# A change to a kernel

A Trainium2 kernel in raw Bass. Each change is traced through the code before it is run; then its result is given, and at the end why.

## The inputs

From the reference program:

~~~python
D_MODEL = 1024
BATCH = 1
SEQ = 1024
DEPTH = 1
DEC_BATCH = 1
DEC_SEQ = 1024
PAST_LEN = 128
D_MIX = D_MODEL
HEAD_DIM = 64
N_Q_HEADS = 8
N_KV_HEADS = 2
D_ATT = N_Q_HEADS * HEAD_DIM
D_KV = N_KV_HEADS * HEAD_DIM
D_LRU = D_MIX - D_ATT
N_LRU_BLOCKS = 8
LRU_BLOCK = D_LRU // N_LRU_BLOCKS
CONV_W = 4
CONV_PAD_LEFT = 2
LRU_C = 8.0
D_IN = D_ATT + 2 * D_KV + 2 * D_LRU
SPLITS = (D_ATT, D_ATT + D_KV, D_ATT + 2 * D_KV, D_ATT + 2 * D_KV + D_LRU)
GRID_W = 64
ROPE_THETA = 10000.0
ROPE_FREQS = HEAD_DIM // 4
Q_BLOCK = 128
N_EXPERTS = 64
TOP_K = 6
N_GROUPS = 8
TOPK_GROUPS = 4
D_EXPERT = 256
D_SHARED = 256
ROUTED_SCALE = 2.5
MOE_BLOCK = 128
N_MOD = 6
EPS = 1e-6
DN_ALPHA = (2.0 * DEPTH) ** 0.25
DN_BETA = (8.0 * DEPTH) ** -0.25
kernel_name = 'hybrid_rglru_gqa_moe_encoder'
~~~

The reference program's inputs, by name, type and shape:

~~~text
x_prompt: float32 [1, 1024, 1024]
x_sample: float32 [1, 1024, 1024]
c_prompt: float32 [1, 1024]
c_sample: float32 [1, 1024]
w_ada: float32 [1, 1024, 6144]
b_ada: float32 [1, 6144]
w_in: float32 [1, 1024, 1792]
q_norm_g: float32 [1, 64]
k_norm_g: float32 [1, 64]
conv_w: float32 [1, 4, 512]
conv_b: float32 [1, 512]
lru_wa: float32 [1, 2, 8, 64, 64]
lru_ba: float32 [1, 2, 512]
lru_wx: float32 [1, 2, 8, 64, 64]
lru_bx: float32 [1, 2, 512]
lru_lambda: float32 [1, 2, 512]
attn_out_g: float32 [1, 512]
lru_out_g: float32 [1, 512]
w_out: float32 [1, 1024, 1024]
ln1_g: float32 [1, 1024]
ln1_b: float32 [1, 1024]
w_router: float32 [1, 1024, 64]
router_bias: float32 [1, 64]
w_exp_in: float32 [1, 64, 1024, 512]
w_exp_out: float32 [1, 64, 256, 1024]
w_sh_in: float32 [1, 1024, 512]
w_sh_out: float32 [1, 256, 1024]
ln2_g: float32 [1, 1024]
ln2_b: float32 [1, 1024]
~~~

## The kernel

This version passes the check below. Parts that the changes do not touch are left out, as marked.

~~~python
from contextlib import ExitStack
import numpy as np
import concourse.bass as bass
from concourse import mybir
F32 = mybir.dt.float32
I32 = mybir.dt.int32
U32 = mybir.dt.uint32
ALU = mybir.AluOpType
ACT = mybir.ActivationFunctionType
AX = mybir.AxisListType
P = 128
D = 1024
KD = D // P
NB = 2
SEQ = 1024
T = NB * SEQ
NT = T // P
HD = 64
NQ = 8
NKV = 2
NH = NQ + NKV
# ... lines 22 to 32 left out
N_EXP = 64
TOP_K = 6
N_GRP = 8
TOP_GRP = 4
D_E = 256
# ... lines 38 to 43 stand in the diff
    eng.sem_inc(sem, 1)
class Chain:
    def __init__(self, eng, sem, trip=0, per=0, base=0):
        self.eng, self.sem, self.trip, self.per, self.base, self.n = eng, sem, trip, per, base, 0
# ... lines 48 to 53 left out
def front(nc, a, keep, hr, qx, cst, mod_d, lru_d, list_d, acc_d, u2_d, apart):
# ... lines 55 to 62 left out
    with ExitStack() as ctx:
        sb = lambda n, s, d=F32: ctx.enter_context(nc.sbuf_tensor("fr_" + n, s, d))
        ps = lambda n, s: ctx.enter_context(nc.psum_tensor("fr_" + n, s, F32))
        sem = lambda n: used.append(nc.alloc_semaphore("fr_" + n)) or used[-1]
# ... lines 67 to 69 left out
        xg = sb("xg", [P, 4, D])
# ... lines 71 to 84 left out
        half = sb("half", [P, NH])
# ... lines 86 to 97 left out
        pG = ps("pG", [P, 2, 512])
        t1, t2 = t12[:, 0, :], t12[:, 1, :]
        ident = cst[:, 0, :]
# ... lines 101 to 138 left out
        TURNED = {0: (1, 0, 4), 1: (1, 4, 8), SLOTS - 4: (2, 0, 4), SLOTS - 3: (2, 4, 8), SLOTS: (3, 0, 4), SLOTS + 1: (3, 4, 8)}
        turn_use, rot_use, uses = {}, {}, 0
# ... lines 141 to 647 left out
def attention(nc, hr, mod_d, lru_d, w_out, chan_gain, qx, keep, lruT, shared, apart):
    qT, kT, v = keep
    wo, cg, cst, grow, mrow, rms = shared
    GQ = NQ // NKV
# ... lines 652 to 655 left out
    with ExitStack() as ctx:
        sb = lambda n, s, d=F32: ctx.enter_context(nc.sbuf_tensor(n, s, d))
        ps = lambda n, s: ctx.enter_context(nc.psum_tensor(n, s, F32))
        sem = lambda n: used.append(nc.alloc_semaphore("at_" + n)) or used[-1]
# ... lines 660 to 674 left out
        pB = ps("at_pB", [P, 512])
# ... lines 676 to 829 left out
        def _(pe):
            ident, ones = cst[:, 0, :], cst[:, 2, :]
            def scores(n):
# ... lines 833 to 838 left out
                for h in range(2):
                    rows = slice(h * HD, (h + 1) * HD)
# ... lines 841 to 879 left out
            for n in range(END):
# ... lines 881 to 892 left out
                t = is_tile(n, 16)
                if t is not None:
# ... lines 895 to 901 stand in the diff
    S = 32
    wi, wo, g2, xg, raw, gidx, w_in, gathered, raw_in = left
    w_exp_in, w_exp_out = weights
# ... lines 905 to 931 stand in the diff
            sp.dma_start(wi[:, r, :, :], src_in).then_inc(w_in[r], 16)
            sp.dma_start(wo[:, r, :, :], src_out).then_inc(w_in[r], 16)
        for r in range(RING):
            if r:
                load(r, w_exp_in[r].rearrange("(k p) f -> p k f", p=P), w_exp_out[r].rearrange("(c p) d -> p c d", p=P))
                sp.wait_ge(w_in[r - 1], 32)
            sp.sem_inc(w_ready, 1)
        with sp.Fori(1, N_EXP // RING) as q:
            for r in range(RING):
                done = sp.value_load(count_d[:, bass.ds(q * RING + (r + 1), 1)], min_val=0, max_val=MAXB)
                sp.wait_ge(y_mm, done + 1)
                load(r, w_exp_in[bass.ds(q * RING + r, 1)].rearrange("a (k p) f -> p (a k) f", p=P),
                     w_exp_out[bass.ds(q * RING + r, 1)].rearrange("a (c p) d -> p (a c) d", p=P))
                sp.wait_ge(w_in[(r - 1) % RING], q * 32 + 32)
                sp.sem_inc(w_ready, 1)
        sp.wait_ge(w_in[RING - 1], (N_EXP // RING + 1) * 32)
        sp.sem_inc(w_ready, 1)
    def gpsimd_part(pool):
        def places(b, u):
            if not isinstance(b, int) or b >= 2:
                pool.wait_ge(x_turned, b - 1)
            nc.gpsimd.tensor_copy(gidx[:, u, :], quarter[:, bass.ds(b, 1), :].rearrange("p a g -> p (a g)")).then_inc(gidx_ready, 1)
        def gather(b, u):
            pool.wait_ge(gidx_ready, b + 1)
            passed(pool, apart)
            for g in range(4):
                nc.gpsimd.indirect_dma_start(xg[:, u, g, :], None, u2_q, bass.IndirectOffsetOnAxis(ap=gidx[:, u, g:g + 1].bitcast(U32), axis=0)).then_inc(gathered[u], 16)
        pool.wait_ge(quarter_ready, 1)
# ... lines 960 to 966 stand in the diff
            gather(b, b - 2)
        for s in range(len(z_stored)):
            pool.wait_ge(z_stored[s], 16 * ((NT - 1 - s) // len(z_stored) + 1))
# ... lines 970 to 987 stand in the diff
                add(t * 2 + u, u, True)
        for j in range(4):
            add(n * 2 + j, j % 2, False, j == 3)
    def scalar_part(act):
        def silu(b):
            act.wait_ge(h_mm, b + 2)
# ... lines 994 to 1024 stand in the diff
            dve.wait_ge(h_mm, b)
            nc.vector.transpose(xT[:, u, :, :].rearrange("p k (g j) -> p g k j", g=4), xg[:, u, :, :].rearrange("p g (k i) -> p g k i", i=S)).then_inc(x_turned, 1)
# ... lines 1027 to 1039 stand in the diff
        dve.wait_ge(tables_out, 32)
        n = pairs(dve)
        def result(b, u):
            dve.wait_ge(y_ready, b + 1)
            nc.vector.scalar_tensor_tensor(G, g2[:, 1, :], second[:, bass.ds(b, 1)], g2[:, 0, :], ALU.mult, ALU.add).then_inc(gate_ready, 1)
# ... lines 1045 to 1054 left out
        last = (n + 1) * 2
        gate(last + 1)
        result(last, 0)
        result(last + 1, 1)
    def tensor_part(pe):
        pe.sem_inc(h_mm, 1)
# ... lines 1061 to 1103 stand in the diff
        pe.reg_mov(there, expert_of(1))
# ... lines 1105 to 1115 stand in the diff
                b = t * 2 + u
                first(b + 1, 1 - u, kept(there))
                later = expert_of(b + 2)
                second(b)
                pe.reg_mov(here, kept(there))
                pe.reg_mov(there, later)
        last = (n + 1) * 2
        first(last + 1, 1, kept(there))
        second(last)
        pe.reg_mov(here, kept(there))
# ... lines 1126 to 1132 stand in the diff
    z = ring[:].rearrange("p r k f -> p (r k f)").rearrange("p (t d) -> p t d", d=D)
    junk = xt[:, 0:2, :]
    nmu, sqs, ve, rstd = [small[:, k * NT:(k + 1) * NT] for k in range(4)]
    st, mv = small[:, 64:76].rearrange("p (a s) -> p a s", a=2), small[:, 76:78]
    ln_in, mean_ready, squared, var_ready, rstd_ready, centred, done, stored, steps = (
        sem("ln_in"), sem("mean_ready"), sem("squared"), sem("var_ready"), sem("rstd_ready"), sem("centred"), sem("done"),
        sem("stored"), sem("steps"))
# ... lines 1140 to 1153 stand in the diff
            sp.dma_start(y_d[t * P:(t + 1) * P, :], z[:, t, :]).then_inc(stored, 16)
        sp.wait_ge(stored, 16 * NT)
    def gpsimd_part(pool):
        for t in range(NT):
# ... lines 1158 to 1164 stand in the diff
            act.wait_ge(loaded[t], 16)
            if n:
                act.wait_ge(mean_ready, n)
            nc.scalar.activation(junk[:, 0, :], z[:, t, :], ACT.Copy, scale=-1.0 / D, accum_out=nmu[:, t:t + 1]).then_inc(mean_ready, 1)
# ... lines 1169 to 1181 left out
    def vector_part(dve):
        step = Chain(dve, steps)
# ... lines 1184 to 1199 left out
        for t in range(NT):
# ... lines 1201 to 1208 left out
            nc.vector.scalar_tensor_tensor(z[:, t, :], z[:, t, :], rstd[:, t:t + 1], ln[:, 1, :], ALU.mult, ALU.add).then_inc(done, 1)
    return sync_part, gpsimd_part, scalar_part, vector_part
def mixing(nc, x, mod_d, w_out, weights, shared, keep, qx, lruT, u2_d, route, left, exp_weights, result, apart):
    wo, cg, cst, grow, mrow, rms = shared
    w_router, w_sh_in, w_sh_out, router_bias, ln1_rows, iota_d, token, quad_d = weights
    list_d, acc_d, count_d, block_d = route
    first_w, second_w, gates, xg, raw, gidx, w_in_exp, gathered, raw_in = left
    GQ = NQ // NKV
    NX = 3
    FC = D_E // P
    KT = NT // NB
    LATE = NT - 4
    with ExitStack() as ctx:
        sb = lambda n, s, d=F32: ctx.enter_context(nc.sbuf_tensor(n, s, d))
        ps = lambda n, s: ctx.enter_context(nc.psum_tensor(n, s, F32))
        sem = lambda n: ctx.enter_context(nc.semaphore("mx_" + n))
        wsi, wso = sb("mx_wsi", [P, KD, 2 * D_E + N_EXP]), sb("mx_wso", [P, NB, D_E // P, D])
        rb, ln, iota, tokf = sb("mx_rb", [P, N_EXP]), sb("mx_ln", [P, 2, D]), sb("mx_iota", [P, N_EXP]), sb("mx_tokf", [P, 1])
        attT, stg, ut = keep[0], keep[1][:].rearrange("p b g t -> p b (g t)"), keep[2][:].rearrange("p (s n) d -> p s (n d)", s=2)
        xt = sb("mx_x", [P, NX, D])
        uT_last = qx[:].rearrange("p a i t -> p (a i) t")
        sl = sb("mx_silu", [P, D_E])
        hg = sb("mx_h", [P, D_E])
        hT = sb("mx_hT", [P, FC, P])
        g2 = sb("mx_g2", [P, D])
        half = sb("mx_half", [P, 2 * NT])
# ... lines 1235 to 1237 left out
        sm = sb("mx_sm", [P, 8])
        ez = sb("mx_ez", [P, 2, N_EXP])
        sg = sb("mx_sg", [P, N_EXP])
# ... lines 1241 to 1249 left out
        oh = sb("mx_oh", [P, TOP_K, N_EXP])
        junk = sb("mx_junk", [P, 2, TOP_K, N_EXP])
        wk = sb("mx_wk", [P, 8])
        rk = sb("mx_rk", [P, N_EXP])
        rkk = sb("mx_rkk", [P, 8])
        slots = sb("mx_slots", [P, 2, TOP_K], I32)
# ... lines 1256 to 1262 stand in the diff
        pA = ps("mx_pA", [P, 2, 512])
        pU = ps("mx_pU", [P, 2, 512])
        pH = ps("mx_pH", [P, 512])
        pB = ps("mx_pB", [P, 512])
        late_cols = lambda i, a: lruT[:, :, (2 * (i - 1 - LATE) + a) * P:(2 * (i - 1 - LATE) + a + 1) * P]
        uT = lambda i, k: late_cols(i, k // 4)[:, k % 4, :] if LATE < i < NT else uT_last[:, k, :]
        rows = lambda i: xt[:, i % NX, :] if i < NT - 1 else g2[:]
        in_ln = lambda k: ln[:, 0, k * D_E:(k + 1) * D_E]
        silu_of = lambda i: in_ln(i - NT + 2) if NT - 2 <= i < NT else sl[:]
# ... lines 1272 to 1278 stand in the diff
        once, x_in, stg_in, wo_folded = sem("once"), [sem(f"x_in{s}") for s in range(NX)], [sem("stg_in0"), sem("stg_in1")], sem("wo_folded")
        grow_in, tokf_in, ln_in, w_in, r_in = sem("grow_in"), sem("tokf_in"), sem("ln_in"), sem("w_in"), sem("r_in")
        pl_mm, pa_mm, l_added, a_added = sem("pl_mm"), sem("pa_mm"), sem("l_added"), sem("a_added")
        var1, rstd1, x1_ready, z_stored, var2, rstd2, u2_ready, u2_stored = (
            sem("var1"), sem("rstd1"), sem("x1_ready"), [sem(f"z_stored{s}") for s in range(NX)], sem("var2"), sem("rstd2"), sem("u2_ready"),
            [sem("u2_stored0"), sem("u2_stored1")])
        up_mm, ut_mm, ut_copied, h_mm, silu_ready, h_ready, ht_mm, ht_copied = (sem("up_mm"), sem("ut_mm"), sem("ut_copied"), sem("h_mm"), sem("silu_ready"), sem("h_ready"),
                                                                        sem("ht_mm"), sem("ht_copied"))
        log_mm, ez_ready, y_mm, z_ready, g2_in, wso_folded = sem("log_mm"), sem("ez_ready"), sem("y_mm"), sem("z_ready"), sem("g2_in"), sem("wso_folded")
        m_ready, rank_mm, slots_ready, listed = sem("m_ready"), sem("rank_mm"), sem("slots_ready"), [sem("listed0"), sem("listed1")]
        count_mm, tables_ready, tables_out, steps, tok0_ready = sem("count_mm"), sem("tables_ready"), sem("tables_out"), sem("dve_steps"), sem("tok0_ready")
# ... lines 1290 to 1298 stand in the diff
            def load_x(t):
                if t == NT - 1:
                    sp.wait_ge(wso_folded, NB * FC)
                elif t >= NX:
                    sp.wait_ge(z_stored[t % NX], 16 * (t // NX))
# ... lines 1304 to 1327 left out
            for i in range(NT):
# ... lines 1329 to 1343 left out
                if i == KT:
                    for b in range(NB):
                        sp.dma_start(gates[:, b, :], gate2(b)).then_inc(gate_in, 16)
            sp.wait_ge(pl_mm, NT)
            sp.wait_ge(pa_mm, NT)
            sp.dma_start(first_w[:, 0, :, :], exp_weights[0][0].rearrange("(k p) f -> p k f", p=P)).then_inc(w_in_exp[0], 16)
            sp.dma_start(second_w[:, 0, :, :], exp_weights[1][0].rearrange("(c p) d -> p c d", p=P)).then_inc(w_in_exp[0], 16)
            for r in range(2):
                sp.wait_ge(listed[r], 16 * TOP_K * NT // 2)
            for q in range(4):
# ... lines 1354 to 1360 stand in the diff
            sp.wait_ge(tables_out, 32)
            exp_sync(sp)
            out_sync(sp)
        @block.gpsimd
        def _(pool):
# ... lines 1366 to 1370 left out
            for i in range(NT + 2):
# ... lines 1372 to 1376 left out
                if i >= 2:
# ... lines 1378 to 1380 left out
                    for k in range(TOP_K):
                        nc.gpsimd.indirect_dma_start(list_d, bass.IndirectOffsetOnAxis(ap=slots[:, r, k:k + 1].bitcast(U32), axis=0),
                                                     entry[:, r, k, :], None).then_inc(listed[r], 16)
            for r in range(2):
# ... lines 1385 to 1392 stand in the diff
            pool.wait_ge(gidx_ready, 1)
            passed(pool, apart)
            for g in range(4):
                nc.gpsimd.indirect_dma_start(xg[:, 0, g, :], None, u2_d.rearrange("t (a f) -> (t a) f", a=4),
                                             bass.IndirectOffsetOnAxis(ap=gidx[:, 0, g:g + 1].bitcast(U32), axis=0)).then_inc(gathered[0], 16)
# ... lines 1398 to 1400 left out
        def _(act):
# ... lines 1402 to 1415 left out
            def silu(i):
                act.wait_ge(h_mm, i)
                if i == NT - 2:
                    act.wait_ge(x1_ready, NT)
                elif i == NT:
                    act.wait_ge(h_ready, LATE + 1)
                elif 1 < i < NT - 2:
                    act.wait_ge(h_ready, i - 1)
                nc.scalar.activation(silu_of(i), bank_of(i)[:, N_EXP:FIRST] if i <= LATE else bank_of(i)[:, 0:D_E], ACT.Silu).then_inc(silu_ready, 1)
# ... lines 1425 to 1459 left out
        def _(dve):
# ... lines 1461 to 1565 left out
            def ranks(i):
# ... lines 1567 to 1573 left out
                if i >= 2:
                    dve.wait_ge(listed[r], 16 * TOP_K * (i // 2))
                step(nc.vector.tensor_copy(entry[:, r, :, 1].bitcast(F32), wk[:, 0:TOP_K]))
                step(nc.vector.tensor_copy(entry[:, r, :, 0], tokf[:].to_broadcast([P, TOP_K])))
                step(nc.vector.tensor_scalar(tokf[:], tokf[:], float(P), None, ALU.add))
# ... lines 1579 to 1610 stand in the diff
                dve.wait_ge(ids_in, 64)
                nc.vector.tensor_scalar(gidx[:, 0, :], ids[:], 4.0, quad[:], ALU.mult, ALU.add).then_inc(gidx_ready, 1)
# ... lines 1613 to 1648 left out
        def _(pe):
            ident, tri, ones = cst[:, 0, :], cst[:, 1, :], cst[:, 2, :]
# ... lines 1651 to 1717 left out
            def rank(i, read):
# ... lines 1719 to 1723 left out
                nc.tensor.matmul(pB[:, RNK:RNK + N_EXP], tri, M[:], start=True, stop=False)
                nc.tensor.matmul(pB[:, RNK:RNK + N_EXP], ones, Msum[:], start=False, stop=True).then_inc(rank_mm, 1)
# ... lines 1726 to 1732 stand in the diff
                if i:
                    pe.wait_ge(a_added, i)
# ... lines 1735 to 1780 left out
            exp_pe(pe)
def program(nc, a, scratch, y_d):
    mod_d = scratch("s_mod", (NB, N_MOD * D), F32)
# ... lines 1784 to 1790 stand in the diff
        sb = lambda n, s, d=F32: ctx.enter_context(nc.sbuf_tensor(n, s, d))
        keep = qT, kT, v = (sb("qT", [P, NQ // NKV, T]), sb("kT", [P, NB, NKV, SEQ // 2]), sb("v", [P, NT, NKV * HD]))
        qx, cst = sb("qx", [P, 2, NQ // NKV, P]), sb("mx_cst", [P, 3, P])
# ... lines 1794 to 1796 left out
        part = lambda k, inner: ring[:, 2 * k:2 * k + 2, :, :].rearrange("p a k f -> p (a k f)").rearrange("p (w f) -> p w f", w=inner)
        wo = part(0, 2).rearrange("p w (i d) -> p w i d", d=D)
        lruT = part(1, KL)
        cg, grow, mrow, rms = (sb("mx_cg", [P, 2, NQ // NKV]), sb("mx_grow", [P, D]), sb("mx_mrow", [P, NB, 2, D]), sb("mx_rms", [P, 2 * NT]))
        attention(nc, hr, mod_d, lru_d, a["w_out"], a["chan_gain"], qx, keep, lruT, (wo, cg, cst, grow, mrow, rms), apart)
# ... lines 1802 to 1808 stand in the diff
        left = (first_w, second_w, gates, xg, raw, gidx, w_in, gathered, raw_in)
        weights = (a["w_exp_in"], a["w_exp_out"])
        mixing(nc, a["x"], mod_d, a["w_out"], rows, (wo, cg, cst, grow, mrow, rms), keep, qx, lruT, u2_d, (list_d, acc_d, count_d, block_d), left, weights, (a["ln2"], y_d), apart)
    shared.close()
def rope_tables():
    t = np.arange(SEQ)
# ... lines 1815 to 1819 left out
def layout(i):
    w = {k: np.asarray(v)[0] for k, v in i.items() if not k.startswith(("x_", "c_"))}
    G = NQ // NKV
# ... lines 1823 to 1859 left out
~~~

## The check

Each version is built for the chip and then run in the instruction-level simulator with its race detector on. The run must end, and the outputs must be finite and agree with the reference within bounds. A version can fail by a data race, a semaphore race, a deadlock, NaN or inf, wrong values, a read of memory that it has not written, or a refusal by the build. The simulator fills memory that was never written with NaN and refuses most reads of bytes that still belong to an earlier tile.

## Change 1, to the kernel above

~~~diff
--- before.py
+++ after.py
@@ -38,6 +38,8 @@
 ROUTED_SCALE = 2.5
 GRID_W = 64
 RING = 4
+HALVES = 2
+ROWS = P // HALVES
 CUMS = RING + 1 + N_EXP
 ROPE_FREQS = HD // 4
 def passed(eng, sem):
@@ -895,7 +897,7 @@
                     square_sum(0, asum, asum_ready, t, ssa_mm, turned(n))
     nc.clear_and_free_semaphores(used)
     nc.all_engine_barrier()
-def experts(nc, ctx, u2_d, acc_d, count_d, block_d, left, weights, cst, places_left, banks, signals, apart):
+def experts(nc, ctx, u2_d, acc_d, count_d, block_d, left, weights, cst, places_left, own, banks, signals, apart):
     FH = 2 * D_E
     FC = D_E // P
     Q = D // 4
@@ -905,27 +907,32 @@
     ident = cst[:, 0, :]
     wsi, wso, sl, hg, hT = places_left
     pL, pA, pY, pH, pG = banks
-    tables_out, z_stored, z_ready = signals
+    tables_out, z_stored, z_ready, u2_stored = signals
+    own_in, own_out = own
     sem = lambda n: ctx.enter_context(nc.semaphore("ex_" + n))
-    sidx = ctx.enter_context(nc.sbuf_tensor("ex_sidx", [P, 2], I32))
+    sidx = ctx.enter_context(nc.sbuf_tensor("ex_sidx", [P, 2, HALVES], I32))
     piece = lambda flat, k, n=1: flat[:, k * 2 * P:(k + n) * 2 * P]
     xT = piece(wsi, 0, 8).rearrange("p (u k t) -> p u k t", u=2, k=KD)
-    G, tokf = piece(wsi, 8, 4), piece(wsi, 12).rearrange("p (c t) -> p c t", c=2)
+    G, tokf = piece(wsi, 8, 4), piece(wsi, 12)[:, 0:P]
     tok, wgt, second = piece(wsi, 13).bitcast(I32), piece(wsi, 14), piece(wsi, 15)
     y = piece(wso, 8, 8).rearrange("p (u d) -> p u d", u=2)
-    spread = piece(wso, 0, 4).rearrange("p (c g a j) -> p c g a j", c=2, g=4, a=4)
+    spread = piece(wso, 0, 2).rearrange("p (g a j) -> p g a j", g=4, a=4)
     quarter = piece(wso, 4, 4).bitcast(I32).rearrange("p (b g) -> p b g", g=4)
+    tok_of = tok.rearrange("p (c b) -> p c b", c=HALVES)
+    raw_rows = raw.rearrange("p c t x -> p (c t) x")
     u2_q = u2_d.rearrange("t (a f) -> (t a) f", a=4)
     tokf_ready, spread_ready, entries_mm, spread_mm, entries_ready, quarter_ready = (
         sem("tokf_ready"), sem("spread_ready"), sem("entries_mm"), sem("spread_mm"), sem("entries_ready"), sem("quarter_ready"))
     gidx_ready, sidx_ready, scattered = sem("gidx_ready"), sem("sidx_ready"), sem("scattered")
     y_free = sem("y_free")
+    in_ready, out_ready = sem("in_ready"), sem("out_ready")
     w_ready, gate_ready = sem("w_ready"), sem("gate_ready")
     x_turned, h_mm, silu_ready, h_ready, g_mm, g_copied, y_mm, y_ready = (
         sem("x_turned"), sem("h_mm"), sem("silu_ready"), sem("h_ready"), sem("g_mm"), sem("g_copied"), sem("y_mm"), sem("y_ready"))
-    MAXB = N_EXP + T * TOP_K // P
+    MINB, MAXB = T * TOP_K // P, P
+    IN_PARTS = ((0, 2), (2, 4), (4, 8))
     def pairs(eng):
-        return eng.value_load(count_d[:, CUMS:CUMS + 1], min_val=N_EXP - 3, max_val=MAXB) // 2
+        return eng.value_load(count_d[:, CUMS:CUMS + 1], min_val=MINB - 3, max_val=MAXB - 3) // 2
     def sync_part(sp):
         sp.sem_inc(w_in[RING - 1], 32)
         def load(r, src_in, src_out):
@@ -960,7 +967,6 @@
         pool.sem_inc(gidx_ready, 1)
         places(1, 1)
         gather(1, 1)
-        pool.wait_ge(quarter_ready, 2)
         pool.wait_ge(entries_ready, 2)
         for b in range(2, 4):
             places(b, b - 2)
@@ -970,18 +976,23 @@
         pool.wait_ge(tables_out, 32)
         n = pairs(pool)
         def add(b, u, more, last=False):
-            nc.gpsimd.tensor_copy(sidx[:, u:u + 1], tok[:, bass.ds(b, 1)]).then_inc(sidx_ready, 1)
+            mixed = pool.value_load(block_d[:, bass.ds(b + 2 * P, 1)], min_val=0, max_val=16)
+            nc.gpsimd.tensor_copy(sidx[0:ROWS, u, :], tok_of[0:ROWS, :, bass.ds(b, 1)].rearrange("p c a -> p (c a)")).then_inc(sidx_ready, 1)
             if more:
                 places(b + 4, u)
             pool.wait_ge(sidx_ready, b + 1)
             pool.wait_ge(y_ready, b + 2)
             passed(pool, apart)
-            nc.gpsimd.indirect_dma_start(acc_d, bass.IndirectOffsetOnAxis(ap=sidx[:, u:u + 1].bitcast(U32), axis=0), y[:, u, :], None,
-                                         compute_op=ALU.add).then_inc(scattered, 16)
+            for h, rows in enumerate((slice(0, ROWS), slice(ROWS, P))):
+                if h:
+                    pool.wait_ge(scattered, mixed + b * 32)
+                    passed(pool, apart)
+                nc.gpsimd.indirect_dma_start(acc_d, bass.IndirectOffsetOnAxis(ap=sidx[0:ROWS, u, h:h + 1].bitcast(U32), axis=0), y[rows, u, :], None,
+                                             compute_op=ALU.add).then_inc(scattered, 16)
             if more:
                 gather(b + 4, u)
             if not last:
-                pool.wait_ge(scattered, b * 16 + 16)
+                pool.wait_ge(scattered, b * 32 + 32)
                 pool.sem_inc(y_free, 1)
         with pool.Fori(0, n) as t:
             for u in range(2):
@@ -994,31 +1005,53 @@
             if not isinstance(b, int):
                 act.wait_ge(h_ready, b)
             nc.scalar.activation(sl[:], pH[:, 0:D_E], ACT.Silu).then_inc(silu_ready, 1)
+        here, there = act.alloc_register("ex_own_here"), act.alloc_register("ex_own_there")
+        def kept(reg):
+            return act.snap(reg, min_val=0, max_val=N_EXP - 1)
+        def expert_of(b):
+            return act.value_load(block_d[:, bass.ds(b + P, 1)], min_val=0, max_val=N_EXP - 1)
+        def first_weights(e):
+            act.wait_ge(w_ready, e + 2)
+            slot = e % RING
+            for k0, k1 in IN_PARTS:
+                nc.scalar.activation(own_in(k0, k1), wi[:, bass.ds(slot, 1), k0:k1, :].rearrange("p a k f -> p (a k f)"), ACT.Copy).then_inc(in_ready, 1)
+        def second_weights(e):
+            nc.scalar.activation(own_out, wo[:, bass.ds(e % RING, 1), :, :].rearrange("p a c d -> p (a c) d"), ACT.Copy).then_inc(out_ready, 1)
         act.wait_ge(entries_mm, 1)
-        nc.scalar.activation(wgt, pA[:, 1, 0:2 * P], ACT.Copy).then_inc(entries_ready, 1)
-        silu(0)
+        nc.scalar.activation(wgt[:, 0:P], pA[:, 1, 0:P], ACT.Copy).then_inc(entries_ready, 1)
         act.wait_ge(tables_out, 32)
         n = pairs(act)
+        act.reg_mov(here, expert_of(1))
+        for r in range(2):
+            act.wait_ge(u2_stored[r], 16 * NT // 2)
+        first_weights(kept(here))
+        silu(0)
+        nc.scalar.activation(own_out, wo[:, 0, :, :], ACT.Copy).then_inc(out_ready, 1)
         def gated_rows(b):
             act.wait_ge(g_mm, b + 1)
             nc.scalar.activation(hT[:], pG[:, 0:FC * P].rearrange("p (c t) -> p c t", t=P), ACT.Copy).then_inc(g_copied, 1)
         with act.Fori(0, n + 1) as t:
             for u in range(2):
                 b = t * 2 + u
+                act.reg_mov(there, expert_of(b + 2))
                 gated_rows(b)
                 silu(b + 1)
+                first_weights(kept(there))
+                act.wait_ge(y_mm, b + 2)
+                second_weights(kept(here))
+                act.reg_mov(here, kept(there))
         last = (n + 1) * 2
         gated_rows(last)
         silu(last + 1)
+        act.wait_ge(y_mm, last + 2)
+        second_weights(kept(here))
         gated_rows(last + 1)
     def vector_places(dve):
-        dve.wait_ge(raw_in, 32)
-        nc.vector.tensor_copy(tokf[:], raw[:, :, :, 0]).then_inc(tokf_ready, 1)
+        dve.wait_ge(raw_in, 16 * HALVES)
+        nc.vector.tensor_copy(tokf, raw_rows[:, :, 0]).then_inc(tokf_ready, 1)
         dve.wait_ge(tokf_ready, 1)
-        for c in range(2):
-            for a in range(4):
-                nc.vector.tensor_scalar(spread[:, c, :, a, :], tokf[:, c, :].rearrange("p (g j) -> p g j", j=S), 4.0, float(a),
-                                        ALU.mult, ALU.add).then_inc(spread_ready, 1)
+        for a in range(4):
+            nc.vector.tensor_scalar(spread[:, :, a, :], tokf.rearrange("p (g j) -> p g j", j=S), 4.0, float(a), ALU.mult, ALU.add).then_inc(spread_ready, 1)
     def vector_part(dve):
         def turn(b, u):
             dve.wait_ge(gathered[u], (b - u) * 32 + 64)
@@ -1027,13 +1060,12 @@
         def gate(b):
             dve.wait_ge(silu_ready, b + 1)
             nc.vector.tensor_tensor(hg[:], sl[:], pH[:, D_E:FH], ALU.mult).then_inc(h_ready, 1)
-        for c in range(2):
-            dve.wait_ge(spread_mm, c + 1)
-            nc.vector.tensor_copy(quarter[:, c * P:(c + 1) * P, :].rearrange("p b g -> p g b"), pL[:, c, :].rearrange("p (g b) -> p g b", g=4)).then_inc(quarter_ready, 1)
+        dve.wait_ge(spread_mm, 1)
+        nc.vector.tensor_copy(quarter[:, 0:P, :].rearrange("p b g -> p g b"), pL[:, 0, :].rearrange("p (g b) -> p g b", g=4)).then_inc(quarter_ready, 1)
         turn(0, 0)
         dve.wait_ge(entries_mm, 2)
-        nc.vector.tensor_scalar(second, pA[:, 0, 0:2 * P], float(SEQ) - 0.5, None, ALU.is_ge)
-        nc.vector.tensor_copy(tok, pA[:, 0, 0:2 * P]).then_inc(entries_ready, 1)
+        nc.vector.tensor_scalar(second[:, 0:P], pA[:, 0, 0:P], float(SEQ) - 0.5, None, ALU.is_ge)
+        nc.vector.tensor_copy(tok[0:ROWS, :], pA[0:ROWS, 0, 0:2 * P]).then_inc(entries_ready, 1)
         turn(1, 1)
         dve.wait_ge(entries_ready, 2)
         gate(0)
@@ -1061,43 +1093,47 @@
         pe.sem_inc(y_mm, 1)
         pe.sem_inc(y_ready, 1)
         pe.sem_inc(y_free, 2)
-        pe.wait_ge(raw_in, 32)
+        pe.wait_ge(raw_in, 16 * HALVES)
         pe.wait_ge(z_ready, NT - 1)
-        for c in range(2):
-            m = nc.tensor.transpose(pA[:, 1, c * P:(c + 1) * P], raw[:, c, :, 1].bitcast(F32), ident)
-        m.then_inc(entries_mm, 1)
-        for c in range(2):
-            pe.wait_ge(spread_ready, 4 * (c + 1))
-            for g in range(4):
-                m = nc.tensor.transpose(pL[:, c, g * P:(g + 1) * P], spread[:, c, g, :, :].rearrange("p a j -> p (a j)"), ident)
-            m.then_inc(spread_mm, 1)
-        pe.wait_ge(tokf_ready, 1)
-        for c in range(2):
-            m = nc.tensor.transpose(pA[:, 0, c * P:(c + 1) * P], tokf[:, c, :], ident)
-        m.then_inc(entries_mm, 1)
+        nc.tensor.transpose(pA[:, 1, 0:P], raw_rows[:, :, 1].bitcast(F32), ident).then_inc(entries_mm, 1)
+        pe.wait_ge(spread_ready, 4)
+        for g in range(4):
+            m = nc.tensor.transpose(pL[:, 0, g * P:(g + 1) * P], spread[:, g, :, :].rearrange("p a j -> p (a j)"), ident)
+        m.then_inc(spread_mm, 1)
+        nc.tensor.transpose(pA[:, 0, 0:P], tokf, ident)
+        nc.tensor.transpose(pA[0:ROWS, 0, P:2 * P], tokf[:, ROWS:], ident).then_inc(entries_mm, 1)
         def expert_of(b):
             return pe.value_load(block_d[:, bass.ds(b, 1)], min_val=0, max_val=N_EXP - 1)
         here, there = pe.alloc_register("ex_here"), pe.alloc_register("ex_there")
+        low, high = slice(0, ROWS), slice(ROWS, P)
         def kept(reg):
             return pe.snap(reg, min_val=0, max_val=N_EXP - 1)
         def gated(b):
             pe.wait_ge(h_ready, b + 1)
             for c in range(FC):
-                m = nc.tensor.transpose(pG[:, c * P:(c + 1) * P], hg[:, c * P:(c + 1) * P], ident)
+                for half in (low, high):
+                    m = nc.tensor.matmul(pG[half, c * P:(c + 1) * P], hg[:, c * P + half.start:c * P + half.stop], ident, start=True, stop=True)
             m.then_inc(g_mm, 1)
+        def first_block():
+            pe.wait_ge(w_ready, 2)
+            pe.wait_ge(x_turned, 1)
+            for k in range(KD):
+                m = nc.tensor.matmul(pH[:], xT[:, 0, k, :], wi[:, 0, k, :], start=(k == 0), stop=(k == KD - 1))
+            m.then_inc(h_mm, 1)
         def first(b, u, e):
             pe.wait_ge(w_ready, e + 2)
             pe.wait_ge(x_turned, b + 1)
-            if not isinstance(b, int):
-                pe.wait_ge(h_ready, b)
+            pe.wait_ge(h_ready, b)
             slot = e % RING
-            for k in range(KD):
-                if k == KD // 2 and not isinstance(b, int):
+            for p, (k0, k1) in enumerate(IN_PARTS):
+                if k0 == KD // 2:
                     gated(b - 1)
-                m = nc.tensor.matmul(pH[:], xT[:, u, k, :], wi[:, bass.ds(slot, 1), k, :].rearrange("p a f -> p (a f)"),
-                                     start=(k == 0), stop=(k == KD - 1))
+                pe.wait_ge(in_ready, (b - 1) * len(IN_PARTS) + p + 1)
+                for k in range(k0, k1):
+                    nc.tensor.matmul(pH[low, :], xT[:, u, k, low], wi[:, bass.ds(slot, 1), k, :].rearrange("p a f -> p (a f)"), start=(k == 0), stop=(k == KD - 1))
+                    m = nc.tensor.matmul(pH[high, :], xT[:, u, k, high], own_in(k, k + 1), start=(k == 0), stop=(k == KD - 1))
             m.then_inc(h_mm, 1)
-        first(0, 0, 0)
+        first_block()
         pe.wait_ge(tables_out, 32)
         n = pairs(pe)
         pe.reg_mov(here, expert_of(0))
@@ -1105,11 +1141,13 @@
         def second(b):
             pe.wait_ge(g_copied, b + 1)
             pe.wait_ge(y_ready, b + 1)
+            pe.wait_ge(out_ready, b + 1)
             slot = kept(here) % RING
             for h in range(2):
+                cols = slice(h * 512, (h + 1) * 512)
                 for c in range(FC):
-                    m = nc.tensor.matmul(pY[:, h, :], hT[:, c, :], wo[:, bass.ds(slot, 1), c, h * 512:(h + 1) * 512].rearrange("p a d -> p (a d)"),
-                                         start=(c == 0), stop=(c == FC - 1))
+                    nc.tensor.matmul(pY[low, h, :], hT[:, c, low], wo[:, bass.ds(slot, 1), c, cols].rearrange("p a d -> p (a d)"), start=(c == 0), stop=(c == FC - 1))
+                    m = nc.tensor.matmul(pY[high, h, :], hT[:, c, high], own_out[:, c, cols], start=(c == 0), stop=(c == FC - 1))
             m.then_inc(y_mm, 1)
         with pe.Fori(0, n + 1) as t:
             for u in range(2):
@@ -1126,7 +1164,7 @@
         gated(last + 1)
         second(last + 1)
     return (sync_part, gpsimd_part, scalar_part, vector_places, vector_part, tensor_part), (pairs, MAXB, scattered, h_mm)
-def output(nc, ctx, acc_d, count_d, ln2_rows, y_d, places_left, added, rows_used, apart):
+def output(nc, ctx, acc_d, count_d, ln2_rows, y_d, places_left, added, apart):
     ring, ln, xt, half, small = places_left
     pairs, MAXB, scattered, h_mm = added
     sem = lambda n: ctx.enter_context(nc.semaphore("out_" + n))
@@ -1140,14 +1178,12 @@
     turns = [0] + list(range(2, NT))
     loaded = [sem(f"loaded{t}") for t in range(NT)]
     def sync_part(sp):
-        sp.wait_ge(rows_used, NT)
+        blocks = sp.value_load(count_d[:, RING + N_EXP:RING + N_EXP + 1], min_val=T * TOP_K // P, max_val=MAXB)
+        n = (blocks + 1) // 2
+        sp.wait_ge(h_mm, n * 2 + 1)
         sp.dma_start(ln[:], ln2_rows.partition_broadcast(P)).then_inc(ln_in, 16)
-        blocks = sp.value_load(count_d[:, RING + N_EXP:RING + N_EXP + 1], min_val=N_EXP, max_val=MAXB)
-        n = (blocks + 1) // 2
-        sp.wait_ge(scattered, blocks * 16)
+        sp.wait_ge(scattered, blocks * 32)
         for t in range(NT):
-            if t == NT - NT // RING:
-                sp.wait_ge(h_mm, n * 2 + 1)
             sp.dma_start(z[:, t, :], acc_d[t * P:(t + 1) * P, :]).then_inc(loaded[t], 16)
         for t in range(NT):
             sp.wait_ge(done, t + 1)
@@ -1158,7 +1194,7 @@
             pool.wait_ge(var_ready, t + 1)
             nc.gpsimd.tensor_tensor(rstd[:, t:t + 1], ve[:, t:t + 1], half, ALU.pow).then_inc(rstd_ready, 1)
         pairs_but_two = pairs(pool)
-        pool.wait_ge(scattered, pairs_but_two * 32 + 64)
+        pool.wait_ge(scattered, pairs_but_two * 64 + 128)
     def scalar_part(act):
         def mean(n):
             t = turns[n]
@@ -1256,7 +1292,8 @@
         entry = sb("mx_entry", [P, 2, TOP_K, 2], I32)
         tok0 = sb("mx_tok0", [P, 1])
         cumi = sb("mx_cumi", [P, CUMS + 1], I32)
-        blk = sb("mx_blk", [P, 2], I32)
+        blk = sb("mx_blk", [P, HALVES], I32)
+        tb = sb("mx_tb", [P, 12])
         ids = sb("mx_ids", [P, 4], I32)
         quad = sb("mx_quad", [P, 1])
         pL = ps("mx_pL", [P, 2, 512])
@@ -1272,7 +1309,7 @@
         gated_of = lambda i: in_ln(i - NT + 4) if NT - 2 <= i < NT else hg[:]
         bank_of = lambda i: pA[:, i - NT + 2, :] if NT - 2 <= i < NT else pH[:]
         result_of = lambda i: pL if i == NT - 1 else pU
-        block_row = junk[0:2, 1, 0:2, :].rearrange("p a e -> p (a e)").bitcast(I32)
+        block_row = junk[0:3, 1, 0:2, :].rearrange("p a e -> p (a e)").bitcast(I32)
         R1, R2, V1, V2 = range(4)
         UP, LOG, RNK = 0, D_E, D_E + N_EXP
         FIRST = N_EXP + D_E
@@ -1290,9 +1327,11 @@
         blocks_mm, rms_ready = sem("blocks_mm"), sem("rms_ready")
         gate_in, gate_diff, ids_in, gidx_ready = sem("gate_in"), sem("gate_diff"), sem("ids_in"), sem("gidx_ready")
         wsi_flat, wso_flat = wsi[:].rearrange("p k f -> p (k f)"), wso[:].rearrange("p b c d -> p (b c d)")
-        (exp_sync, exp_pool, exp_act, exp_places, exp_dve, exp_pe), added = experts(nc, ctx, u2_d, acc_d, count_d, block_d, left, exp_weights, cst, (wsi_flat, wso_flat, sl, hg, hT),
-                                                               (pL, pA, pU, pH, pB), (tables_out, z_stored, z_ready), apart)
-        out_sync, out_pool, out_act, out_dve = output(nc, ctx, acc_d, count_d, *result, (left[0], ln, xt, half[:, 0:1], oh[:].rearrange("p k e -> p (k e)")), added, ht_mm, apart)
+        in_places = keep[2][:].rearrange("p n d -> p (n d)"), ln[:].rearrange("p a d -> p (a d)")
+        own_in = lambda k0, k1: in_places[k0 // 4][:, k0 % 4 * 512:(k0 % 4 + k1 - k0) * 512]
+        (exp_sync, exp_pool, exp_act, exp_places, exp_dve, exp_pe), added = experts(nc, ctx, u2_d, acc_d, count_d, block_d, left, exp_weights, cst, (wsi_flat, wso_flat, sl, hg, hT), (own_in, mrow[:, 1, :, :]),
+                                                               (pL, pA, pU, pH, pB), (tables_out, z_stored, z_ready, u2_stored), apart)
+        out_sync, out_pool, out_act, out_dve = output(nc, ctx, acc_d, count_d, *result, (left[0], ln, xt, half[:, 0:1], oh[:].rearrange("p k e -> p (k e)")), added, apart)
         block = ctx.enter_context(nc.Block())
         @block.sync
         def _(sp):
@@ -1354,7 +1393,7 @@
                 sp.dma_start(ids[32 * q:32 * q + 32, :].unsqueeze(2), list_d[0:P, 0:1].rearrange("(g j) c -> j g c", g=4), allow_slow_non_contiguous=True).then_inc(ids_in, 16)
             sp.wait_ge(tables_ready, 5)
             sp.dma_start(count_d, cumi[0:1, :]).then_inc(tables_out, 16)
-            sp.dma_start(block_d.rearrange("a (c p) -> (a c) p", p=P), block_row).then_inc(tables_out, 16)
+            sp.dma_start(block_d[:, 0:3 * P].rearrange("a (c p) -> (a c) p", p=P), block_row).then_inc(tables_out, 16)
             for t in range(LATE, NT):
                 store_z(t)
             sp.wait_ge(h_mm, NT)
@@ -1385,8 +1424,8 @@
                 pool.wait_ge(listed[r], 16 * TOP_K * NT // 2)
             pool.wait_ge(tables_ready, 1)
             passed(pool, apart)
-            for c in range(2):
-                nc.gpsimd.indirect_dma_start(raw[:, c, :, :].rearrange("p t c -> p (t c)"), None, list_d.rearrange("(b t) c -> b (t c)", t=P),
+            for c in range(HALVES):
+                nc.gpsimd.indirect_dma_start(raw[:, c, :, :].rearrange("p t c -> p (t c)"), None, list_d.rearrange("(b t) c -> b (t c)", t=ROWS),
                                              bass.IndirectOffsetOnAxis(ap=blk[:, c:c + 1].bitcast(U32), axis=0)).then_inc(raw_in, 16)
             for r in range(2):
                 pool.wait_ge(u2_stored[r], 16 * NT // 2)
@@ -1579,32 +1618,44 @@
                 nc.vector.tensor_copy(slots[:, r, :], rkk[:, 0:TOP_K]).then_inc(slots_ready, 1)
             def tables():
                 dve.wait_ge(count_mm, 1)
-                nblk, cum, pair = ez[:, 0, :], sg, lambda k: sm[:, k:k + 2]
-                by_block = lambda x: x.unsqueeze(1).to_broadcast([P, 2, N_EXP])
-                by_expert = lambda x: x.unsqueeze(2).to_broadcast([P, 2, N_EXP])
-                step(nc.vector.tensor_scalar(nblk, pL[:, 1, 0:N_EXP], 1.0 / P, 0.5 - 0.5 / P, ALU.mult, ALU.add))
-                step(nc.vector.tensor_scalar(nblk, nblk, float(2 ** 23), None, ALU.add))
-                step(nc.vector.tensor_scalar(nblk, nblk, -float(2 ** 23), 1.0, ALU.add, ALU.max))
+                nblk, cum, done = ez[:, 0, :], sg, ez[:, 1, :]
+                part, over_sum, at, rows = tb[:, 0:2], tb[:, 2:4], tb[:, 4:6], tb[:, 6:9]
+                over_n = rows[:, 0:2]
+                by_part = lambda x: x.unsqueeze(1).to_broadcast([P, HALVES, N_EXP])
+                by_expert = lambda x: x.unsqueeze(2).to_broadcast([P, HALVES, N_EXP])
+                def rounded_up(out, x, n, least):
+                    step(nc.vector.tensor_scalar(out, x, 1.0 / n, 0.5 - 0.5 / n, ALU.mult, ALU.add))
+                    step(nc.vector.tensor_scalar(out, out, float(2 ** 23), None, ALU.add))
+                    step(nc.vector.tensor_scalar(out, out, -float(2 ** 23), least, ALU.add, ALU.max))
+                rounded_up(nblk, pL[:, 1, 0:N_EXP], ROWS, 1.0)
+                step(nc.vector.tensor_scalar(nblk[:, 0:1], nblk[:, 0:1], float(HALVES), None, ALU.max))
                 step(nc.vector.tensor_scalar(rk[:], nblk, 0.0, 1.0, ALU.mult, ALU.add))
                 step(nc.vector.tensor_tensor_scan(cum[:], rk[:], nblk, 0.0, ALU.mult, ALU.add))
-                step(nc.vector.tensor_scalar(sm[:, 4:5], tok0[:], 0.0, None, ALU.add))
-                step(nc.vector.tensor_scalar(sm[:, 5:6], tok0[:], float(P), None, ALU.add))
-                over, part = junk[:, 0, 0:2, :], junk[:, 0, 2:4, :]
-                step(nc.vector.tensor_tensor(over, by_block(cum[:]), by_expert(pair(4)), ALU.is_le))
-                step(nc.vector.tensor_reduce(wk[:, 0:2], over, AX.X, ALU.add))
-                step(nc.vector.tensor_tensor(part, over, by_block(nblk), ALU.mult))
-                step(nc.vector.tensor_reduce(wk[:, 2:4], part, AX.X, ALU.add))
-                step(nc.vector.tensor_tensor(wk[:, 4:6], pair(4), wk[:, 2:4], ALU.subtract))
-                step(nc.vector.scalar_tensor_tensor(wk[:, 4:6], wk[:, 0:2], float(NT), wk[:, 4:6], ALU.mult, ALU.add))
-                step(nc.vector.tensor_scalar(wk[:, 4:6], wk[:, 4:6], float(N_EXP * NT), None, ALU.min))
-                nc.vector.tensor_copy(blk[:, 0:2], wk[:, 4:6]).then_inc(tables_ready, 1)
-                nc.vector.tensor_scalar(wk[:, 0:2], wk[:, 0:2], float(N_EXP - 1), None, ALU.min).then_inc(tables_ready, 1)
-                nc.vector.tensor_copy(cumi[:, RING + 1:RING + 1 + N_EXP], cum[:]).then_inc(tables_ready, 1)
-                step(nc.vector.tensor_scalar(sm[:, 6:7], cum[:, N_EXP - 1:N_EXP], -3.0, None, ALU.add))
+                for c in range(HALVES):
+                    i = nc.vector.tensor_scalar(part[:, c:c + 1], tok0[:], float(HALVES), float(c), ALU.mult, ALU.add)
+                step(i)
+                over, before = junk[:, 0, 0:HALVES, :], junk[:, 1, 0:HALVES, :]
+                step(nc.vector.tensor_tensor(over, by_part(cum[:]), by_expert(part), ALU.is_le))
+                step(nc.vector.tensor_reduce(over_n, over, AX.X, ALU.add))
+                step(nc.vector.tensor_tensor(before, over, by_part(nblk), ALU.mult))
+                step(nc.vector.tensor_reduce(over_sum, before, AX.X, ALU.add))
+                step(nc.vector.tensor_tensor(at, part, over_sum, ALU.subtract))
+                step(nc.vector.scalar_tensor_tensor(at, over_n, float(T // ROWS), at, ALU.mult, ALU.add))
+                for c in range(HALVES):
+                    i = nc.vector.tensor_scalar(at[:, c:c + 1], at[:, c:c + 1], float(N_EXP * T // ROWS + c), None, ALU.min)
+                step(i)
+                nc.vector.tensor_copy(blk[:], at).then_inc(tables_ready, 1)
+                step(nc.vector.tensor_tensor(rows[:, 2:3], over_n[:, 1:2], over_n[:, 0:1], ALU.is_gt))
+                step(nc.vector.scalar_tensor_tensor(rows[:, 2:3], tok0[:], 0.0, rows[:, 2:3], ALU.is_equal, ALU.max))
+                step(nc.vector.tensor_scalar(rows[:, 2:3], rows[:, 2:3], 16.0, None, ALU.mult))
+                nc.vector.tensor_scalar(over_n, over_n, float(N_EXP - 1), None, ALU.min).then_inc(tables_ready, 1)
+                rounded_up(done, cum[:], HALVES, 1.0)
+                nc.vector.tensor_copy(cumi[:, RING + 1:RING + 1 + N_EXP], done).then_inc(tables_ready, 1)
+                step(nc.vector.tensor_scalar(sm[:, 6:7], done[:, N_EXP - 1:N_EXP], -3.0, None, ALU.add))
                 nc.vector.tensor_copy(cumi[:, CUMS:CUMS + 1], sm[:, 6:7]).then_inc(tables_ready, 1)
             def block_rows():
                 dve.wait_ge(blocks_mm, 1)
-                nc.vector.tensor_copy(block_row, pB[0:2, LOG:LOG + P]).then_inc(tables_ready, 1)
+                nc.vector.tensor_copy(block_row, pB[0:3, LOG:LOG + P]).then_inc(tables_ready, 1)
             def places():
                 dve.wait_ge(gate_in, 32)
                 nc.vector.tensor_tensor(gates[:, 1, :], gates[:, 1, :], gates[:, 0, :], ALU.subtract).then_inc(gate_diff, 1)
@@ -1726,7 +1777,7 @@
             def block_experts():
                 pe.wait_ge(slots_ready, NT)
                 pe.wait_ge(tables_ready, 2)
-                nc.tensor.transpose(pB[0:2, LOG:LOG + P], wk[:, 0:2], ident).then_inc(blocks_mm, 1)
+                nc.tensor.transpose(pB[0:3, LOG:LOG + P], tb[:, 6:9], ident).then_inc(blocks_mm, 1)
             lru_half(0, 0)
             lru_half(0, 1)
             for i in range(NT):
@@ -1784,7 +1835,7 @@
     lru_d = scratch("s_lru", (D_LRU, T), F32)
     u2_d, acc_d = scratch("s_u2", (T + P, D), F32), scratch("s_acc", (T + P, D), F32)
     list_d = scratch("s_list", (N_EXP * T + P, 2), I32)
-    count_d, block_d = scratch("s_count", (1, CUMS + 1), I32), scratch("s_block", (1, 2 * P), I32)
+    count_d, block_d = scratch("s_count", (1, CUMS + 1), I32), scratch("s_block", (1, 4 * P), I32)
     shared = ExitStack()
     apart = shared.enter_context(nc.semaphore("apart"))
     with ExitStack() as ctx:
@@ -1802,7 +1853,7 @@
         rows = (a["w_router"], a["w_sh_in"], a["w_sh_out"], a["router_bias"], a["ln1"], a["iota"], a["token"], a["quad"])
         first_w, second_w = ring, qT[:].rearrange("p r (c d) -> p r c d", d=D)
         gates, xg = mrow[:, 0, :, :], kT[:].rearrange("p b g t -> p (b g t)").rearrange("p (u g f) -> p u g f", u=2, g=4)
-        raw = grow[:, 0:4 * P].bitcast(I32).rearrange("p (c t x) -> p c t x", c=2, x=2)
+        raw = grow[:, 0:2 * P].bitcast(I32).rearrange("p (c t x) -> p c t x", c=HALVES, x=2)
         gidx = sb("ex_gidx", [P, 2, 4], I32)
         w_in = [shared.enter_context(nc.semaphore(f"ex_w_in{r}")) for r in range(RING)]
         gathered, raw_in = [shared.enter_context(nc.semaphore(f"ex_gathered{u}")) for u in range(2)], shared.enter_context(nc.semaphore("ex_raw_in"))
~~~

### Trace

1. Hunks in order.
- `HALVES = 2`, `ROWS = 64`.
- `experts` gains `own`, `u2_stored`, `in_ready` and `out_ready`. `sidx` becomes [P,2,2]; `tokf` and `spread` shrink; `MAXB = 128`.
- GpSimd: `wait_ge(quarter_ready, 2)` is removed. `add` makes two scatters, separated by a wait on `mixed + b*32`.
- ScalarE copies the upper half's weights into `own_in` (`v`, `ln`) and `own_out` (`mrow[:,1]`).
- VectorE: one `spread` group; `tok` is copied on 64 partitions.
- TensorE: half matmuls into `pG`, `pH` and `pY`; `gated` becomes a matmul against `ident`.
- `output`: the `ln` load waits on `h_mm`; `scattered` counts double.
- `tables` counts 64-row parts; `block_d` holds three rows in 4P entries; `raw` is halved.

2. Tables. An expert gets max(1, ceil(count/64)) parts, and expert 0 at least 2. There are 2048·6 = 12288 entries, hence 192 to about 256 parts and 96 to 128 blocks, matching `MINB` and `MAXB`.
`part = 2p + c`, and `over_n` is that part's expert. `at = 32·e + offset` indexes `list_d` viewed in 64-row units: 131200/64 = 2050 rows. The clamp gives at most 2048 + 1 = 2049, which is in bounds.
The closing `min` on `over_n` follows three `step` instructions after its last readers. `block_row` aliases `before` in `junk[:,1]`, whose reader `over_sum` is stepped long before `blocks_mm`.

3. `block_d` reads. With n = (blocks−3)//2, 128 blocks give n = 62 and last = 126.
TensorE reads up to b+2 = 2n+3 = 127, and ScalarE up to 128+127 = 255. GpSimd reads b+256 with b ≤ 2n+3, so at most 383. All lie below the 384 entries written. Every read follows `wait_ge(tables_out, 32)`.

4. `gated`. The old line transposed `hg[:, c*P:(c+1)*P]` into out[f, t]. The new one has lhsT = hg[t, 64 f-columns] and rhs = `ident`, so out[f, t'] = hg[t', f] for 64 features on partitions `half`. The result is the same.
The low and high outputs occupy quadrants 0–1 and 2–3 of one bank. The Trainium skill, "PSUM — Partial Sum Buffer", states that a first matmul clears bits only in the quadrants it writes and that groups in different quadrants are independent. The interleaved `pH[low]`/`pH[high]` and `pY[low]`/`pY[high]` groups therefore both accumulate. All have K = 128, so no two row tiles are involved.

5. `own_in` reuse: can ScalarE overwrite a part that TensorE still reads? In trip b, `first_weights` for block b+2 follows `silu(b+1)`, which waits `h_mm ≥ b+3`. That value is the initial 1 plus blocks 0..b+1, so `first(b+1)` is complete.
The counts agree. The prelude copy for block 1 gives `in_ready` 1..3, and `first(1)` waits 1, 2, 3. Block j waits 3(j−1)+p+1. The last trip, b = 2n+1, copies block 2n+3 = last+1.
`own_in(4,8)` is `ln[:, 0:2048]`, and `own_in(2,4)` is columns 1024..2048 of `v`.

6. First write to `v` and `ln`. `ut` aliases `v`, and the `u2_stored` waits of 128 each cover its stores.
`ln[:,0]` holds `silu_of` and `gated_of` for i = 14, 15. The old `ln` load waited `ht_mm ≥ NT`; the new ScalarE copy has no such line. It follows `entries_mm ≥ 1`, which TensorE raises from a transpose after all its mixing matmuls, so TensorE's readers are done. The VectorE readers feed those matmuls through `h_ready`.
The mixing lines that read `mrow[:,1]` are left out. The first `own_out` write follows `silu(0)`, hence `h_mm ≥ 2`, `x_turned` and the `u2_stored` waits.

7. `own_out` reuse. The prelude copy gives `out_ready` = 1 for `second(0)`. Block 0 is wholly expert 0 because of the forced two parts.
In trip b the line `act.wait_ge(y_mm, b + 2)` means `second(b)` is done. `here` is then high(b+1), and `second(b+1)` waits `out_ready ≥ b+2`. The tail waits `y_mm ≥ last+2` and supplies last+2 for `second(last+1)`.

8. Ring overwrite. Slot e%4 is reloaded after `y_mm ≥ done+1`, where done = ceil(cum_e/2), that is, after `second(done−1)`. A block using e in either half has index ≤ done−1. ScalarE's copies for block j precede `first(j)` and `second(j)` through `in_ready` and `out_ready`, so they are covered.

9. Deadlock: ScalarE now waits `w_ready ≥ e+2` for e = high(b+2) before it issues `second_weights` for block b+1.
The sync loop raises `w_ready` to E+1 after issuing load E and waiting for E−1. Value e+2 thus needs the issue of load e+1, which waits on done_{e−3}. The count index q·4+r+1 = E+1 maps to `cumi[5+(E−4)]`, which confirms the offset.
At that point TensorE can reach `y_mm = b+2`, so done_{e−3} ≤ b+1 is required. Block b+2's high part is 2b+5, so cum_{e−1} ≤ 2b+5. With one part each at least, cum_{e−3} ≤ 2b+3, and ceil gives b+2.
The bound fails only when experts e−2 and e−1 have one part each (≤ 64 tokens) and cum_{e−1} = 2b+5 exactly. Then `second(b+1)` needs an `out_ready` that ScalarE issues only after the blocked wait.
The mean load is 192 tokens per expert, so this takes two adjacent cold experts with odd parity. It depends on the data, and the router bias draw is not printed. The TensorE side, with `there` = low(b+1), is looser. In the prelude high(1) ≤ 2, which needs `w_ready` 4 and no `y_mm`.

10. Scatter. Rows 0..63 of `tok_of[:,0,b]` are the low tokens, and `tok_of[:,1,b]` comes from the transpose of `tokf[:, 64:]` into `pA[0:64, 0, 128:256]`. `second` reads `pA[:,0,0:128]` on all partitions, all of them written.
At block b, `scattered` is 32b on entry, held there by the previous `b*32+32` wait. For mixed halves the wait is 32b+16 with only the first DMA in flight, so it orders the two accumulates. For unmixed halves the wait is already met, and one expert's tokens are distinct.
Padding slots are the open point. Block 0 is forced mixed. Two all-padding parts past the end both have `over_n` = 64 before the clamp, so they are unmixed, but they read rows 2048 and 2049, which suggests distinct dummy tokens. How `list_d` is prefilled is left out. The last part of an expert holds padding whose token could equal no real one.
A wait threshold taken at runtime from DRAM, and already met, names a value that earlier waits fixed, so it is unambiguous.

11. `output`. With n' = ceil(blocks/2), `h_mm ≥ 2n'+1` means `first(2n'−1)` is done. For 128 blocks that is 127 = last+1; for 127 blocks, n = 62 and n' = 64 give the same. The `ln` load therefore follows the last `own_in` read.
The `z` loads into `ring` follow that wait too, and ScalarE's `wi` copies precede it through `in_ready`. `scattered` ends at (2n+4)·32, so both waits are reachable.

12. Legality. ScalarE reads SBUF at a register offset in fp32, and ScalarE allocates two named registers. The indirect DMA takes offsets on partitions 0..63 with its source on 64..127; the Trainium skill does not say whether these must match. SBUF grows by under 100 bytes per partition.

13. Weighing. No fault is certain. The riskiest new accesses are the ScalarE overwrites of `own_in` and `own_out`, closed by `silu`'s `h_mm` wait and by `act.wait_ge(y_mm, b + 2)`. What remains possible is the data-dependent deadlock of step 9, then a race among padding rows in unmixed scatters or on unseen readers of `ln` and `mrow`. A pass is the likeliest result.

Verdict before the run: it passes the check (chance of passing: 62 in 100).

### Result

The version deadlocked.

~~~text
DeadlockException: Deadlock detected!
simulate(): machine quiescent with 6 timeline(s) still parked — deadlock:
  Core 0: PE waits for ACT, ACT waits for SP, SP waits for PE.
  The program has branches, so an instruction said to be still to come may never run.
  Core 0: PE is stuck at I-13743 (FusedRegOps, just before kernel.py:1133): ex_in_ready (Sem175) is 84 and must be >= 85. ACT I-9718 (Activation, kernel.py:1017) adds 1 on each pass of its loop, and ACT is stuck in that loop at I-13718; 5 more instructions would add to it.
  Core 0: ACT is stuck at I-13718 (FusedRegOps, just before kernel.py:1017): ex_w_ready (Sem177) is 19 and must be >= 20. SP I-8369 (EventSemaphore, just before kernel.py:948) adds 1 on each pass of its loop, and SP is stuck in that loop at I-13666; 4 more instructions would add to it.
  Core 0: SP is stuck at I-13666 (FusedRegOps, just before kernel.py:939): ex_y_mm (Sem185) is 29 and must be >= 30. PE I-13290 (Matmult, kernel.py:1150) adds 1 on each pass of its loop, and PE is stuck in that loop at I-13743; 3 more instructions would add to it.
  Core 0: PL is stuck at I-9072 (EventSemaphore, just before kernel.py:990): ex_y_ready (Sem186) is 29 and must be >= 30. DVE I-11850 (TensorScalarPtr, kernel.py:1080) adds 1 on each pass of its loop, and DVE is stuck in that loop at I-11836; 3 more instructions would add to it.
  ... the rest is left out
~~~

## Trying a fix

Step 9 found this: ACT's `w_ready` 19 against 20 is expert 18 for block 29 (b = 27); SP needs `y_mm` 30 before load 19; PE lacks `in_ready` 85. Landed load 18 must be signalled before SP's `y_mm` wait.

~~~diff
--- before.py
+++ after.py
@@ -947,9 +947,9 @@
             for r in range(RING):
                 done = sp.value_load(count_d[:, bass.ds(q * RING + (r + 1), 1)], min_val=0, max_val=MAXB)
+                sp.wait_ge(w_in[(r - 1) % RING], q * 32 + 32)
+                sp.sem_inc(w_ready, 1)
                 sp.wait_ge(y_mm, done + 1)
                 load(r, w_exp_in[bass.ds(q * RING + r, 1)].rearrange("a (k p) f -> p (a k) f", p=P),
                      w_exp_out[bass.ds(q * RING + r, 1)].rearrange("a (c p) d -> p (a c) d", p=P))
-                sp.wait_ge(w_in[(r - 1) % RING], q * 32 + 32)
-                sp.sem_inc(w_ready, 1)
         sp.wait_ge(w_in[RING - 1], (N_EXP // RING + 1) * 32)
         sp.sem_inc(w_ready, 1)
~~~

Value e+2 of `w_ready` now needs only load e, whose wait uses done of expert e-4. Three experts with at least one part each give cum_{e-4} ≤ 2b+2, so `y_mm` b+2 suffices, which TensorE reaches. The `w_in` and `w_ready` counts stay the same. At most one expert's load is in flight inside the loop. The remaining risk is a race that the deadlock hid, among the scatters or on unseen readers. Chance of passing: 80 in 100.

The patched version passed the check.

The run confirms that the cycle is gone in this routing, and the race detector reported nothing behind it; it was not run on a chip. The patch cures the fault: the signal for expert e now precedes the slot wait of load e+1, and the part counts make this hold for any routing. It gives up the overlap of one expert's load with the next inside the loop. The rest of the change stands.

## Why change 1 failed

The order of lines in `sync_part` decides the case: inside the loop, an expert was announced only after the next load had been issued, so only after the expert three before it had finished. The passing kernel had the same wait on TensorE, but one expert per block, so that expert ended at least three blocks earlier. A chip would hang on the same routing, since no timing breaks the cycle (not run).

The trace in hindsight. Step 9 derived the cycle and its condition, then discounted it: "The mean load is 192 tokens per expert, so this takes two adjacent cold experts with odd parity". It assumed loads near the mean without checking. Step 13 carried this into "A pass is the likeliest result".

The printed code argued otherwise. The floor `1.0` in `rounded_up(nblk, ...)` acts only on an expert with no tokens, so the code provides for empty experts, each with one part (expert 0 with two). `N_GRP` and `TOP_GRP` likely starve neighbouring experts together. A proven cycle on legal routing should have led the ranking.

Step 2 miscounts, without effect: the last reader of `over_n` is the `ALU.is_gt` line, itself the first of the three `step` instructions, so two follow it before the closing `min`.

The padding-row race of steps 10 and 13 concerns lines that the patch does not touch. The run of the patched version reported none; the lines that fill `list_d` are left out, so the printed code does not settle it for other routings.

To carry over. When a change lets one block consume two entries of a weight ring, recompute the slack between the "loaded" signal and the slot-release wait for the smallest legal per-expert counts. A wait cycle that closes there is a deadlock on every routing that meets its condition, and the mean load does not rule such a routing out.
